# A change to a kernel

A Trainium2 kernel in Tile. Each change is traced through the code before it is run; then its result is given, and at the end why.

## The inputs

From the reference program:

~~~python
D_MODEL = 1024
BATCH = 1
SEQ = 1024
DEPTH = 2
DEC_BATCH = 8
DEC_SEQ = 8
PAST_LEN = 256
PAGE_SIZE = 128
N_A_LAYERS = DEPTH // 2
N_B_LAYERS = DEPTH - N_A_LAYERS
SSM_GROUP = 16
N_GROUPS = D_MODEL // SSM_GROUP
SSM_STATE = 64
SSM_CHUNK = 128
DT_MIN = 1e-3
DT_MAX = 1e-1
N_HEADS = 8
HEAD_DIM = 64
V_DIM = 2 * HEAD_DIM
QK_WIDTH = N_HEADS * 2 * HEAD_DIM
V_WIDTH = N_HEADS * V_DIM
D_FF = 2816
CONV_W = 3
Q_BLOCK = 128
NORM_EPS = 1e-6
kernel_name = 'yoco_s5_diffattn_convffn_step'
~~~

The reference program's inputs, by name, type and shape:

~~~text
x_prompt: float32 [1, 1024, 1024]
x_sample: float32 [8, 8, 1024]
state_ssm_re: float32 [1, 8, 64, 64]
state_ssm_im: float32 [1, 8, 64, 64]
state_conv: float32 [2, 8, 2, 5632]
cache_k: float32 [20, 128, 8, 128]
cache_v: float32 [20, 128, 8, 128]
page_table: int32 [8, 2]
a_pre_g: float32 [1, 1024]
a_post_g: float32 [1, 1024]
ssm_lam_re: float32 [1, 64, 64]
ssm_lam_im: float32 [1, 64, 64]
ssm_log_dt: float32 [1, 64]
ssm_b_re: float32 [1, 64, 64, 16]
ssm_b_im: float32 [1, 64, 64, 16]
ssm_c_re: float32 [1, 64, 16, 64]
ssm_c_im: float32 [1, 64, 16, 64]
ssm_d: float32 [1, 1024]
glu_w: float32 [1, 1024, 2048]
kv_norm_g: float32 [1024]
w_k: float32 [1024, 1024]
w_v: float32 [1024, 1024]
b_pre_g: float32 [1, 1024]
b_post_g: float32 [1, 1024]
w_q: float32 [1, 1024, 1024]
lam_q1: float32 [1, 64]
lam_k1: float32 [1, 64]
lam_q2: float32 [1, 64]
lam_k2: float32 [1, 64]
sub_g: float32 [1, 128]
w_o: float32 [1, 1024, 1024]
f_pre_g: float32 [2, 1024]
f_post_g: float32 [2, 1024]
w_up: float32 [2, 1024, 5632]
conv_w: float32 [2, 3, 5632]
conv_b: float32 [2, 5632]
w_down: float32 [2, 2816, 1024]
~~~

## The kernel

This version passes the check below. Parts that the changes do not touch are left out, as marked.

~~~python
import math
from contextlib import ExitStack
import concourse.bass as bass
import concourse.tile as tile
from concourse import mybir
from concourse.bass import ds, ts
from concourse.masks import make_identity
from concourse._compat import with_exitstack
F32 = mybir.dt.float32
BF16 = mybir.dt.bfloat16
F32R = mybir.dt.float32r
I32 = mybir.dt.int32
AF = mybir.ActivationFunctionType
ALU = mybir.AluOpType
AX = mybir.AxisListType
PSUM = bass.MemoryType.PSUM
DRAM = bass.MemoryType.DRAM
P = 128
D = 1024
KT = D // P
SEQ = 1024
NB = 8
NQ = 8
TS = NB * NQ
T = SEQ + TS
NTT = SEQ // P
G = 64
C = 16
S = 64
L = 8
NCH = SEQ // L
NU = NCH + NB
FF = 2816
F2 = 2 * FF
NF = FF // P
NH = 8
HD = 64
VD = 128
PAST = 256
EPS = 1e-6
LAM_INIT = 0.8 - 0.6 * math.exp(-0.3 * 1)
MAGIC = 12582912.0
RSQ_MAGIC = float(0x5F3759DF - (1 << 22) - (1 << 30))
TWO_PI = 6.283185
HALF_PI = 1.5707963
TG = SEQ + 10 * NB
def bc(ap, axis, n):
    a = ap.unsqueeze(axis)
    shp = list(a.shape)
    shp[axis] = n
    return a.broadcast_to(shp)
def consts():
    import numpy as np
    r = np.arange(P)
    h, j, q = r // 16, (r // 8) % 2, r % 8
    rows = np.stack([8.0 * 2.0 ** -(h + 1.0), q, j == 0, j == 1], axis=1).astype(np.float32)
    sel = ((h * NQ + q)[:, None] == np.arange(NH * NQ)[None, :]).astype(np.float32)
    return {"c_rows": rows, "c_sel": sel}
@with_exitstack
def trunk_kernel(ctx, tc, I, O):
    nc = tc.nc
    V = nc.vector
    A = nc.scalar
    PE = nc.tensor
    GP = nc.gpsimd
    uid = [0]
    def nm(s):
        uid[0] += 1
        return f"{s}_{uid[0]}"
    cpool = ctx.enter_context(tc.tile_pool(name="cpool", bufs=1))
    pspool = ctx.enter_context(tc.tile_pool(name="pspool", bufs=1, space=PSUM))
    dpool = ctx.enter_context(tc.tile_pool(name="dpool", bufs=1, space=DRAM))
    xpool = ctx.enter_context(tc.tile_pool(name="xpool", bufs=1, side="right"))
    def psum(tag="mm"):
        return pspool.tile([P, 512], F32, tag=tag, name=nm(tag), bufs=5 if tag == "mm" else 3)
    def psum_t():
        return psum("tr")
    def ctile(shape, tag, dtype=F32):
        return cpool.tile(shape, dtype, tag=tag, name=tag)
# ... lines 80 to 83 left out
    x1d = dpool.tile([T, D], F32, tag="x1d", name="x1d")
    zsd = dpool.tile([24, 96, P], F32, tag="zsd", name="zsd")
    def flat(t, n=512):
        return t[:, 0:n]
    def rstd_from(pool, ss, n, parts, tag, n_mean=D, bufs=None, pre=None):
        kw = {"bufs": bufs} if bufs else {}
        v = pool.tile([P, n], F32, tag=tag + "v", name=nm("rv"), **kw)
        s = pool.tile([P, n], F32, tag=tag + "s", name=nm("rs"), **kw)
        r = pool.tile([P, n], F32, tag=tag + "r", name=nm("rr"), **kw)
# ... lines 93 to 106 left out
    xh = xpool.tile([P, KT, T], F32R, tag="xT_hi", name="xT_hi")
    xl = xpool.tile([P, KT, T], F32R, tag="xT_lo", name="xT_lo")
    def split_evac(hi_ap, lo_ap, ps_ap, scale=None):
        if scale is None:
            A.copy(hi_ap, ps_ap)
            V.tensor_tensor(lo_ap, ps_ap, hi_ap.bitcast(F32), ALU.subtract)
        else:
            A.mul(hi_ap, ps_ap, scale)
            V.scalar_tensor_tensor(lo_ap, ps_ap, scale, hi_ap.bitcast(F32), op0=ALU.mult, op1=ALU.subtract)
    def pexp(pool, out, x, shape, tag):
        def pt(shp, t, dtype=F32):
            return pool.tile(shp, dtype, tag=t, name=nm(t))
# ... lines 119 to 124 left out
        V.tensor_scalar(n, xc, 1.4426950408889634, MAGIC, op0=ALU.mult, op1=ALU.add)
        V.tensor_scalar(n, n, MAGIC, None, op0=ALU.subtract)
# ... lines 127 to 131 left out
        V.tensor_scalar(p2, n, 127.0, 8388608.0, op0=ALU.add, op1=ALU.mult)
        V.scalar_tensor_tensor(out, q, 1.0, p2.bitcast(F32), op0=ALU.add, op1=ALU.mult)
    def s5(then):
        with ExitStack() as c5:
            c5l = ExitStack()
            small = c5.enter_context(tc.tile_pool(name="s5small", bufs=1, side="right"))
            keep = c5l.enter_context(tc.tile_pool(name="s5keep", bufs=1))
            def kt_(shape, tag):
                return (keep if tag in ("Dt", "Yt") else small).tile(shape, F32, tag=tag, name=tag)
            xp = I["x_prompt"][0].rearrange("(k j) d -> k j d", j=L)
            xq = I["x_sample"]
            xsd = dpool.tile([TS, D], F32, tag="xsd", name="xsd")
            def smp(w):
                gw = P // NB * C
                return xsd[:, w * gw : (w + 1) * gw].rearrange("(b j) (g c) -> g b j c", j=L, c=C)
# ... lines 147 to 153 left out
            PH = kt_([P, 4, 8], "PH")
# ... lines 155 to 161 left out
            with tc.tile_pool(name="s5prep", bufs=1, reuse_waits="tile") as pr:
                def pt(shape, tag, dtype=F32):
                    return pr.tile(shape, dtype, tag=tag, name=tag)
# ... lines 165 to 179 left out
                xj = [pr.tile([P, D], F32, tag="xj", name=nm("xj"), bufs=4) for _ in range(4)]
# ... lines 181 to 191 left out
                for j in range(L):
                    if j >= 4:
                        xj.append(pr.tile([P, D], F32, tag="xj", name=nm("xj"), bufs=4))
# ... lines 195 to 246 left out
                R = pt([G, 10, S], "R")
# ... lines 248 to 284 left out
                NT = pt([G, 4, L, 2, S], "NT")
# ... lines 286 to 304 left out
                EX = pt([G, 4, 2, S], "EX")
# ... lines 306 to 362 left out
            bp = c5l.enter_context(tc.tile_pool(name="s5blk", bufs=2, reuse_waits="tile"))
            up = c5l.enter_context(tc.tile_pool(name="s5unit", bufs=2, reuse_waits="tile"))
            BG = 8
            NBK = G // BG
            NE = NCH + 1
# ... lines 368 to 370 left out
            def bt_(tag, bufs=None):
                return bp.tile([P, BG, P], F32, tag=tag, name=nm(tag), **({"bufs": bufs} if bufs else {}))
            M1s = [bt_(f"M1{i}", 1) for i in range(2)]
            Rs = [up.tile([P, 3, NE], F32, tag=f"R{i}", name=f"R{i}", bufs=1) for i in range(3)]
# ... lines 375 to 406 left out
            def load(b):
                zk = bp.tile([P, L, P], F32, tag="zk", name=nm("zk"), bufs=3)
                nc.sync.dma_start(zk, xp[:, :, b * P : (b + 1) * P])
                blocks[b] = [zk]
            def scale(b):
                xg = bt_("xg")
                zk = blocks[b][0]
                blocks[b].append(xg)
                for j in range(L):
                    A.mul(v4(xg)[:, :, j], zk[:, j].rearrange("p (g c) -> p g c", c=C), rs[:, j : j + 1])
                    if j % 4 == 3:
                        yield
            def tables(b):
                gs = slice(b * BG, (b + 1) * BG)
                def tb(w):
                    return Dt[:, w, :, gs].rearrange("p j g -> p g j").unsqueeze(3).broadcast_to([P, BG, L, C])
                def yb(w):
                    return Yt[:, w, gs].unsqueeze(2).broadcast_to([P, BG, L, C])
# ... lines 425 to 440 left out
            def lags(b):
# ... lines 442 to 451 left out
                dd = bp.tile([C, BG, C], F32, tag="dd", name=nm("dd"), bufs=1)
# ... lines 453 to 457 left out
            def ut(tag, w=P, bufs=2):
                return up.tile([P, 3, w], F32, tag=tag, name=nm(tag), bufs=bufs)
# ... lines 460 to 479 left out
            def states(k):
                b, u0, nu = units[k]
                U, M2, za = live[k]
                ps, pw = psum(), psum()
                for i in range(nu):
                    PE.matmul(ps[:, i * NU : (i + 1) * NU], M2[:, i, 0:P], U[:, i], start=True, stop=True)
                for i in range(nu):
                    PE.matmul(pw[:, i * P : (i + 1) * P], M2[:, i, 64 : 64 + P], U[:, i, NB:NU], start=True, stop=True)
                live[k] = U, za, ps, pw
            def factors(k):
                g0, nu = units[k][0] * BG + units[k][1], units[k][2]
                A.copy(Rs[k % 3][:, 0:nu, 1:NCH], bc(r8[:, g0 : g0 + nu], 2, NCH - 1))
            def scan(k):
                b, u0, nu = units[k]
                U, za, ps, pw = live[k]
                R = Rs[k % 3]
# ... lines 496 to 506 left out
                E = ut("E", NE)
# ... lines 508 to 533 left out
            def gelu(k):
                b, u0, nu = units[k]
                zk, ps = blocks[b][0], live.pop(k)
                A.activation(zk[:, :, u0 * C : (u0 + nu) * C].rearrange("p t (u c) -> p u t c", c=C),
                             ps[:, 0 : nu * P].rearrange("p (u t c) -> p u t c", t=L, c=C),
                             AF.Gelu_apprx_tanh)
                zs = up.tile([P, P], F32, tag="zs", name=nm("zs"))
                A.activation(zs[0 : 32 * nu], ps[0 : 32 * nu, 3 * P : 4 * P], AF.Gelu_apprx_tanh)
                nc.sync.dma_start(zsd[k, 0 : 32 * nu], zs[0 : 32 * nu])
            def z_out(b):
                zk = blocks.pop(b)[0]
                pz = [psum_t(), psum()]
                for jh in range(2):
# ... lines 547 to 559 left out
            with tc.manual_schedule():
                def run(*gs):
                    for g in gs:
                        next(g, None)
# ... lines 564 to 575 left out
                for k in range(-1, nun):
                    b, i = k // 3, k % 3
                    if k + 2 < nun:
                        turn(k + 2)
                    zo = z_out(b - 1) if i == b % 2 and b > 0 else iter(())
                    run(zo)
                    if k >= 0:
                        out(k)
                    if i == 1 and b + 1 < NBK:
                        lag = lags(b + 1)
                        run(lag)
# ... lines 587 to 593 left out
                    if k + 2 < nun:
                        factors(k + 2)
                    if i == b % 2 and b > 0 and b + 2 < NBK:
                        load(b + 2)
                    if i == 1 and b + 1 < NBK:
                        run(lag)
                        if b + 2 < NBK:
                            tab = tables(b + 2)
                            run(tab)
                            if b % 2 == 0:
                                ang = angles(b // 2 + 1)
                                run(ang)
                    if i == 2 and b + 2 < NBK:
                        sca = scale(b + 2)
                        run(sca, tab)
                        if b % 2 == 0:
                            run(ang)
                    if i == 0 and b + 1 < NBK:
                        run(sca, tab)
                for _ in z_out(NBK - 1):
# ... lines 614 to 621 left out
            wim = ps[0:G, S:P]
            q = slice(0, G)
            V.tensor_tensor(fs[:, 0], wre, lf[q, 0], ALU.mult)
            V.tensor_tensor(ft[:, 0], wim, lf[q, 1], ALU.mult)
# ... lines 626 to 637 left out
            lre = bc(l4[:, 0], 1, 4)
            lim = bc(l4[:, 1], 1, 4)
            V.tensor_tensor(gs_[:, 0], pv[:, :, 0], lre, ALU.mult)
            V.tensor_tensor(gt_[:, 0], pv[:, :, 1], lim, ALU.mult)
            V.tensor_tensor(gs_[:, 1], pv[:, :, 0], lim, ALU.mult)
            V.tensor_tensor(gt_[:, 1], pv[:, :, 1], lre, ALU.mult)
            V.tensor_tensor(gs_[:, 0], gs_[:, 0], gt_[:, 0], ALU.subtract)
            V.tensor_tensor(gs_[:, 1], gs_[:, 1], gt_[:, 1], ALU.add)
            for s, o in enumerate(("ssm_re_sample", "ssm_im_sample")):
                nc.sync.dma_start(O[o][0].rearrange("(q b) g p -> (b g) q p", b=2), gs_[:, s])
    wstack = ExitStack()
    pools = {}
    ORDER = [NTT] + list(range(NTT))
    ORDER_U = [0, 3, 1, 4, 2, 5, 6, NTT, 7]
    ORDER_O = [NTT, 0, 3, 1, 4, 2, 5, 6, 7]
    def open_w():
        pools["w"] = wstack.enter_context(tc.tile_pool(name="wpool", bufs=1, reuse_waits="tile"))
    def open_dense():
        if "w" not in pools:
            open_w()
        pools["ph"] = wstack.enter_context(tc.tile_pool(name="phase", bufs=1, reuse_waits="tile"))
    def close_dense():
        wstack.close()
        pools.clear()
    NWX = 11
    def wslot(name, dtype=F32):
        c = pools["wc"] = (pools.get("wc", -1) + 1) % NWX
        return pools["w"].tile([P, 1024], dtype, tag=f"wx{c}", name=nm(name), bufs=1)
    def load_w(parts, gains=None):
        wp = pools["w"]
        raw = wp.tile([P, 1024], F32, tag="raw", name=nm("raw"), bufs=2)
        hi, lo = wslot("whi", F32R), wslot("wlo", F32R)
        for view, src in parts:
            nc.sync.dma_start(view(raw), src)
        if gains is not None:
            n = gains.shape[1]
            rv = raw.rearrange("p (n w) -> p n w", n=n)
# ... lines 675 to 678 left out
    NACC, NGR = 14, 5
    def slot(tag, shape=None, dtype=F32):
        al = {"gx": "acc", "post": "acc", "junk": "gr"}
        shp, bufs = {"acc": ([P, 2 + SEQ + NB * 10], NACC), "gx": ([P, 4, 2 * P], NACC), "gr": ([P, 512], NGR),
                     "xr": ([P, D], 2), "junk": ([P, D], NGR), "post": ([P, D], NACC),
                     "cvo": ([P, 4, 18], 2), "cpar": ([P, 2 * NF, 20], 1), "ss": ([P, 1], 4)}[tag]
        tag = al.get(tag, tag)
        return pools["ph"].tile(shape or shp, dtype, tag=tag, name=nm(tag), bufs=bufs)
    def mm3(out, lh, ll, rh, rl, start, stop, skip=False):
        kw = {"skip_group_check": True} if skip else {}
        PE.matmul(out, lh, rh, start=start, stop=False, **kw)
        PE.matmul(out, lh, rl, start=False, stop=False, **kw)
        PE.matmul(out, ll, rh, start=False, stop=stop, **kw)
    def tokens(tt):
        return (tt * P, P) if tt < NTT else (SEQ, TS)
    def row_bcast(src):
        t = slot("post")
        nc.sync.dma_start(t, src.partition_broadcast(P))
        return t
    def square_sum(y, n):
        junk = slot("junk", dtype=BF16)
        ss = slot("ss")
        A.activation(junk[0:n, 0 : y.shape[1]], y, AF.Square, accum_out=ss[0:n])
        return ss[0:n]
    def rms_rstd(t, n):
        return rstd_from(pools["ph"], square_sum(t, n), 1, n, "n1", bufs=4)
    sums = {}
    def part(y, tt, post, cs):
        n = tokens(tt)[1]
        ss = square_sum(y[:, cs], n)
        if tt in sums:
            p = sums[tt]
            V.scalar_tensor_tensor(p, ss, -0.5 / D, p, op0=ALU.mult, op1=ALU.add)
        else:
            p = sums[tt] = pools["ph"].tile([P, 1], F32, tag=f"pre{tt}", name=nm("pre"), bufs=1)[0:n]
            V.tensor_scalar(p, ss, -0.5 / D, -0.5 * EPS, op0=ALU.mult, op1=ALU.add)
        V.tensor_tensor(y[:, cs], y[:, cs], post[0:n, cs], ALU.mult)
    def tail_a(y, tt, post, xsrc, xdst, last=False, rest=slice(0, D)):
        t0, n = tokens(tt)
        xr = slot("xr")
        nc.sync.dma_start(xr[0:n], xsrc(tt))
        halves = (slice(512, D), slice(0, 512)) if last else (slice(0, D),)
        ss = square_sum(y[:, rest], n)
        for hs in halves if last else (rest,):
            V.tensor_tensor(y[:, hs], y[:, hs], post[0:n, hs], ALU.mult)
        r = rstd_from(pools["ph"], ss, 1, n, "n1", bufs=4, pre=sums.pop(tt, None))
        for hs in halves:
            V.scalar_tensor_tensor(y[:, hs], y[:, hs], r[0:n], xr[0:n, hs], op0=ALU.mult, op1=ALU.add)
            nc.sync.dma_start(xdst(tt)[:, hs], y[:, hs])
    def tail_n(y, tt, gain=None):
        n = tokens(tt)[1]
        r = rms_rstd(y, n)
        if gain is None:
            A.mul(y, y, r[0:n])
        else:
            V.scalar_tensor_tensor(y, y, r[0:n], gain[0:n], op0=ALU.mult, op1=ALU.mult)
    def transposed(y, n):
        ps = psum_t()
        m = y.shape[1] // P
        for c in range(m):
            PE.transpose(ps[:, c * n : (c + 1) * n], y[:, c * P : (c + 1) * P], ident[0:n, 0:n])
        return ps[:, 0 : m * n].rearrange("p (c t) -> p c t", c=m)
    def tail_b(y, tt, scale=None):
        t0, n = tokens(tt)
        for h in range(2):
            split_evac(xh[:, 4 * h : 4 * h + 4, t0 : t0 + n], xl[:, 4 * h : 4 * h + 4, t0 : t0 + n],
                       transposed(y[:, 512 * h : 512 * h + 512], n), scale)
    HT = 384
    class Combos:
        def __init__(self):
            self.tiles = [slot("acc", [P, 3, HT], F32R) for _ in range(8)]
        def view(self, s, part, kt, n=1):
            t, a = divmod(4 * s + kt, 3)
            return self.tiles[4 * part + t][:, a : a + n]
        def rhs(self, s, kt):
            return [self.view(s, part, kt)[:, 0] for part in range(2)]
        def store(self, s, t, c0):
            k = 0
            while k < 4:
                n = min(3 - (4 * s + k) % 3, 4 - k)
                hi, lo = [self.view(s, part, k, n)[:, :, c0 : c0 + P] for part in range(2)]
                split_evac(hi, lo, t[:, k : k + n])
                k += n
        def pair(self, ya, yb, tt):
            t0 = tt * P
            tr = lambda y: transposed(y, P)
            t1, t2, t3, t4 = [slot("gr") for _ in range(4)]
            a, b = slice(0, 512), slice(512, D)
            V.tensor_tensor(t1, yb[:, a], ya[:, a], ALU.subtract)
            V.tensor_tensor(t3, yb[:, b], yb[:, a], ALU.subtract)
            V.tensor_tensor(t2, yb[:, b], t1, ALU.subtract)
            V.tensor_tensor(t4, ya[:, b], t2, ALU.subtract)
            split_evac(xh[:, 0:4, t0 : t0 + P], xl[:, 0:4, t0 : t0 + P], tr(t1))
            split_evac(xh[:, 4:8, t0 : t0 + P], xl[:, 4:8, t0 : t0 + P], tr(yb[:, b]))
            for s, t in enumerate((t2, t3, t4)):
                self.store(s, tr(t), t0 - HT)
    class Tail:
        def __init__(self):
            self.n, self.q, self.combos, self.gain, self.lag = [], [], None, None, 2
        def add(self, y, tt, *a, **kw):
            tail_a(y, tt, *a, **kw)
            self.norm()
            self.n.append((y, tt))
            if len(self.q) > self.lag:
                self.pop()
        def norm(self):
            for a in self.n:
                tail_n(*a, self.gain)
            self.q += self.n
            self.n = []
        def pop(self):
            if self.q:
                y, tt = self.q.pop(0)
                if self.combos and HT <= tt * P < 2 * HT:
                    self.combos.pair(self.first, y, tt)
                else:
                    tail_b(y, tt)
                    self.first = y
    tail = Tail()
    def x_in(tt):
        t0, n = tokens(tt)
        return I["x_prompt"][0, t0 : t0 + n] if tt < NTT else I["x_sample"].rearrange("b q d -> (b q) d")
    def x_out(tt):
        t0, n = tokens(tt)
        return O["y_prompt"][0, t0 : t0 + n] if tt < NTT else O["y_sample"].rearrange("b q d -> (b q) d")
    def x_scr(buf):
        def f(tt):
            t0, n = tokens(tt)
            return buf[t0 : t0 + n]
        return f
    def sample_pair(t=None):
        t = slot("gx", [P, KT, 2 * TS], F32R) if t is None else t
        A.copy(t[:, :, 0:TS], xh[:, :, SEQ:T].bitcast(F32))
        V.tensor_copy(t[:, :, TS : 2 * TS], xl[:, :, SEQ:T].bitcast(F32))
        return t
    def tok_mm(tt, units, xsx):
        t0, n = tokens(tt)
        ps = psum()
        for kt in range(KT):
            wh, wl = (u[:, kt % 2] for u in units[kt // 2])
            if n == P:
                mm3(ps, xh[:, kt, t0 : t0 + n], xl[:, kt, t0 : t0 + n], wh, wl, kt == 0, kt == KT - 1)
            else:
                PE.matmul(ps, xsx[:, kt], wh, start=kt == 0, stop=False)
                PE.matmul(ps, xsx[:, kt], wl, start=False, stop=kt == KT - 1)
        return ps
    def half_units(wsrc, half, gains=lambda k2: None):
        wv = wsrc.rearrange("(kt p) f -> p kt f", p=P)
        u3 = lambda t: t.rearrange("p (k f) -> p k f", f=512)
        hs = slice(half * 512, half * 512 + 512)
        units = []
        for k2 in range(KT // 2):
            hi, lo = load_w([(u3, wv[:, 2 * k2 : 2 * k2 + 2, hs])], gains(k2))
            units.append((u3(hi), u3(lo)))
        return units
    def fold_sample(dst, ps, t=None):
        t = slot("gr") if t is None else t
        A.copy(t[0:TS], ps[TS : 2 * TS])
        V.tensor_tensor(dst, ps[0:TS], t[0:TS], ALU.add)
    def glu_units(q):
        wv = I["glu_w"][0].rearrange("(kt p) f -> p kt f", p=P)
        u4 = lambda t: t.rearrange("p (k s f) -> p k s f", k=2, s=2)
        u3 = lambda t: t.rearrange("p (k f) -> p k f", k=2)
        us = []
        for k2 in range(KT // 2):
            hi, lo = load_w([(lambda r, s=s: u4(r)[:, :, s],
                              wv[:, 2 * k2 : 2 * k2 + 2, s * D + q * 256 : s * D + (q + 1) * 256])
                             for s in range(2)])
            us.append((u3(hi), u3(lo)))
        return us
    def glu(ws):
        zt = slot("acc")[0:TS, 0:D]
        zv = zt.rearrange("r (b g c) -> r b g c", g=8, c=16)
        for u in range(3):
            for j in range(min(3, 8 - 3 * u)):
                zs = zsd.rearrange("(b u) r w -> u r b w", u=3)[u, 32 * j : 32 * j + NB]
                nc.sync.dma_start(zv[:, :, 3 * u + j], zs.rearrange("s b (t c) -> (s t) b c", c=16))
        post = row_bcast(I["a_post_g"][0])
        tail.gain = row_bcast(I["f_pre_g"][0])
        ao = {}
        early, late = ORDER_U[:5], ORDER_U[5:]
        for q, tts, end in ((0, ORDER_U, ()), (1, ORDER_U, ()), (2, early, ()), (3, ORDER_U, early), (2, late, late)):
            if q or end:
                ws = glu_units(q)
            qs_ = slice(q * 256, (q + 1) * 256)
            for tt in tts:
                n = tokens(tt)[1]
                if q == 0:
                    ao[tt] = slot("acc")
                    if tt == ORDER_U[4]:
                        tail_b(zt, NTT)
                        xsx = sample_pair()
                ps = tok_mm(tt, ws, None if n == P else xsx)
                if n < P:
                    g = slot("gr")[0:n]
                    fold_sample(g, ps)
                else:
                    g = ps
                sg = slot("gr")
                A.activation(sg[0:n, 0:256], g[:, 256:512], AF.Sigmoid)
                V.tensor_tensor(ao[tt][0:n, qs_], g[:, 0:256], sg[0:n, 0:256], ALU.mult)
                y = ao[tt][0:n, 0:D]
                if tt in end:
                    if tt == 0:
                        tail.combos = Combos()
                    tail.add(y, tt, post, x_in, x_scr(x1d), rest=qs_)
                else:
                    part(y, tt, post, qs_)
            if q == 0:
                conv_params(0)
                lam_column(cpool)
        tail.norm()
    NPAR = 20
    NCV = 18
    LORD = (NTT, 0, 2, 4, 6)
    def conv_params(i):
        cpar = slot("cpar")
        pools["cpar"] = cpar
        for q in range(6):
            fq = min(8, 2 * NF - 8 * q)
            fs = slice(q * 8 * P, (q * 8 + fq) * P)
            rows = slot("xr")
            nc.sync.dma_start(rows[0:3, 0 : fq * P], I["conv_w"][i, :, fs])
            nc.sync.dma_start(rows[3:4, 0 : fq * P], I["conv_b"][i : i + 1, fs])
            nc.sync.dma_start(rows[4:NPAR, 0 : fq * P],
                                I["state_conv"][i].rearrange("b r f -> (b r) f")[:, fs])
            ps = psum_t()
            for f in range(fq):
                PE.transpose(ps[:, f * NPAR : (f + 1) * NPAR], rows[0:NPAR, f * P : (f + 1) * P],
                             ident[0:NPAR, 0:NPAR])
            V.tensor_copy(cpar[:, q * 8 : q * 8 + fq], ps[:, 0 : fq * NPAR].rearrange("p (f r) -> p f r", r=NPAR))
    def ffn_up(i, down):
        cp = pools["cpar"]
        tail.gain = None
        wv = I["w_up"][i].rearrange("(kt p) f -> p kt f", p=P)
        u3 = lambda t: t.rearrange("p (k f) -> p k f", f=P)
        st, cvos = {}, {}
        cb = tail.combos
        def inputs(f):
            raws, hbs = [], []
            for s in range(2):
                raw = pools["w"].tile([P, 1024], F32, tag="raw", name=nm("raw"), bufs=2)
# ... lines 921 to 929 left out
            V.tensor_tensor(s4, a12, s2, ALU.subtract)
            ws = []
            for r in (raws[0], s12, s34, raws[1]):
                hi, lo = u3(wslot("whi", F32R)), u3(wslot("wlo", F32R))
                split_evac(hi, lo, r)
                ws.append((hi, lo))
            for s in range(2):
                hb = slot("acc")
                hs = hb[:, 2 + SEQ :].rearrange("p (b r) -> p b r", r=10)
                GP.memset(hb[:, 0:2], 0.0)
                GP.tensor_copy(hs[:, :, 0:2], cp[:, s * NF + f, 4:NPAR].rearrange("p (b r) -> p b r", r=2))
                hbs.append(hb)
            st[f] = ws, hbs, []
        def prod(ps, w, k0, rhs, start):
            for k in range(4):
                rh, rl = rhs(k)
                mm3(ps[:, 0:HT], w[0][:, k0 + k], w[1][:, k0 + k], rh, rl, start and k == 0, k == 3, True)
        def x(k0, t0):
            return lambda k: (xh[:, k0 + k, t0 : t0 + HT], xl[:, k0 + k, t0 : t0 + HT])
        NAHEAD = 1
        def first(f):
            (wg, w12, w34, wv_), (hg, hv), _ = st[f]
            lo, hi = slice(2, 2 + HT), slice(2 + HT, 2 + 2 * HT)
            p1, p2, p3 = psum(), psum(), psum()
            v1, v2, v3 = [t[:, 0:HT] for t in (p1, p2, p3)]
# ... lines 955 to 975 left out
            yield
        def rest(f, s):
            ws, hbs, _ = st[f]
            hi, lo = ws[3 * s]
            hb = hbs[s]
            n0, wd = 2 * HT, T - 2 * HT
            hs = hb[:, 2 + SEQ :].rearrange("p (b r) -> p b r", r=10)
            ps = psum()
            for kt in range(KT):
                mm3(ps[:, 0:wd], hi[:, kt], lo[:, kt], xh[:, kt, n0:T], xl[:, kt, n0:T], kt == 0, kt == KT - 1)
            wp = SEQ - n0
            A.copy(hb[:, 2 + n0 : 2 + SEQ], ps[:, 0:wp])
            A.copy(hs[:, :, 2:10], ps[:, wp:wd].rearrange("p (b q) -> p b q", q=NQ))
        def conv(f, s):
            _, hbs, hcs = st[f]
            if s == 0 and f % 2 == 0:
                cvos[f] = slot("cvo")
            cvo = cvos[f - f % 2]
            ft = s * NF + f
            hb = hbs[s]
            hs = hb[:, 2 + SEQ :].rearrange("p (b r) -> p b r", r=10)
            hc = slot("acc")[:, 0:TG]
            A.activation(hc, hb[:, 2 : 2 + TG], AF.Identity, bias=cp[:, ft, 3:4], scale=cp[:, ft, 2:3])
# ... lines 999 to 1042 left out
        tail.combos = None
    class Down:
        WOP = ("b11", "t1", "t2", "b21", "b22", "t3", "t4")
        AOP = {"b11": 0, "b21": 1, "t4": 2, "t1": 3, "t2": 4, "t3": 5, "b22": 6}
# ... lines 1047 to 1061 left out
        def weights(self, c):
# ... lines 1063 to 1070 left out
            for e in range(2):
                raw = [pools["w"].tile([P, 1024], F32, tag="raw", name=nm("raw"), bufs=2) for _ in range(2)]
# ... lines 1073 to 1092 left out
        def load(self, c, n=99):
            if c < len(self.plan):
                if c not in self.loads:
                    self.loads[c] = self.weights(c)
                for _ in range(n):
                    if next(self.loads[c], 0) == 0:
                        break
        def piece(self):
            self.np = (self.np + 1) % 10
            return self.pc[self.np] if self.np < 7 else slot("acc", dtype=F32R)[:, 0:896]
        def upto(self, k):
            while self.staged <= min(k, len(self.steps) - 1):
                self.stage(self.staged)
                self.staged += 1
# ... lines 1107 to 1150 left out
        def begin(self):
            self.load(0)
            self.upto(1)
    def ffn_down(dn, i, xsrc, xdst, norm):
        acc = {}
        post = [None]
        nch = len(dn.plan)
        def done(tt):
            n = tokens(tt)[1]
            y = acc[tt][0:n, 0:D]
            if n < P:
                u = slot("xr")
                A.copy(u[0:n], acc[tt][n : 2 * n, 0:D])
                V.tensor_tensor(y, y, u[0:n], ALU.add)
            if norm:
                tail.add(y, tt, post[0], xsrc, xdst)
            else:
                tail_a(y, tt, post[0], xsrc, xdst, tt == NTT - 1)
# ... lines 1169 to 1192 left out
        def add(tt, h, ps):
            a = acc[tt][:, h * 512 : (h + 1) * 512]
            V.tensor_tensor(a, ps, a, ALU.add)
        def sample(k, c):
            gx, ws = dn.gx.pop(k), dn.ws[c]
            def prod(ps, o, w, start):
                for e in range(2):
                    for j in range(2):
                        PE.matmul(ps, gx[:, 2 * e + o, 0 : 2 * TS], ws[e, w][j], start=start and e + j == 0,
                                  stop=e + j == 2, skip_group_check=True)
# ... lines 1203 to 1212 left out
            def prod(ps, w, start):
                for e in range(2):
                    (ah, al), (wh, wl) = gx[e], ws[e, w]
                    o = dn.AOP[w]
                    mm3(ps, ah[:, o], al[:, o], wh, wl, start and e == 0, e == 1, True)
# ... lines 1218 to 1241 left out
        rest, ends = [], []
        def flush():
            while rest:
                g, cn = rest.pop()
                next(g)
                dn.load(cn, 1)
        def finish():
            while ends:
                done(ends.pop(0))
        for k, (c, tt) in enumerate(dn.steps):
# ... lines 1252 to 1287 left out
    def lam_column(lp):
        for t, src in ((kvgc, I["kv_norm_g"]), (bpgc, I["b_pre_g"][0])):
            g = slot("gr")
            nc.sync.dma_start(g[:, 0:KT], src.rearrange("(kt p) -> p kt", p=P))
            A.copy(t, g[:, 0:KT])
        pr_ = lp.tile([P, 2], F32, tag="lpr", name="lpr")
        for k in range(2):
            t = slot("gr")
            a, b = t[:, 0:HD], t[:, HD : 2 * HD]
            nc.sync.dma_start(a, I[f"lam_q{k + 1}"][0].partition_broadcast(P))
            nc.sync.dma_start(b, I[f"lam_k{k + 1}"][0].partition_broadcast(P))
            V.tensor_tensor(a, a, b, ALU.mult)
            V.tensor_reduce(pr_[:, k : k + 1], a, AX.X, ALU.add)
        e = lp.tile([P, 2], F32, tag="le", name="le")
        pexp(lp, e, pr_, [P, 2], "lx")
        V.tensor_tensor(nlam, e[:, 1:2], e[:, 0:1], ALU.subtract)
        V.tensor_scalar(nlam, nlam, -LAM_INIT, None, op0=ALU.add)
        g = slot("gr")
        nc.sync.dma_start(g[:, 0:1], I["sub_g"][0].rearrange("(e o) -> e o", o=1))
        V.tensor_scalar(sgc, g[:, 0:1], 1.0 - LAM_INIT, None, op0=ALU.mult)
    NK = PAST + NQ
    class Samples:
        def __init__(self, pool):
            self.pool = pool
            t = self.t = lambda shape, tag, bufs=1: pool.tile(shape, F32, tag=tag, name=nm(tag), bufs=bufs)
# ... lines 1313 to 1328 left out
            self.pgt = pool.tile([1, NB * 2], I32, tag="pgt", name="pgt", bufs=1)
# ... lines 1330 to 1346 left out
        def new_keys(self):
            ks = slot("acc")[0:TS, 0:D]
            nc.sync.dma_start(ks, kd[SEQ:T])
            self.ksT = slot("cpar", [P, NH, TS])
            ps = psum_t()
            for h in range(NH):
                PE.transpose(ps[:, h * TS : (h + 1) * TS], ks[:, h * P : (h + 1) * P], ident[0:TS, 0:TS])
            V.tensor_copy(self.ksT, ps.rearrange("p (h t) -> p h t", t=TS))
        def page(self, cache, b, n):
            t = slot("acc")
            pg = nc.sync.value_load(self.pgt[0:1, 2 * b + n : 2 * b + n + 1], min_val=0,
                                    max_val=I["cache_k"].shape[0] - 1)
            nc.sync.dma_start(t[:, 0:D], I[cache][ds(pg, 1)].rearrange("o p h e -> (o p) (h e)"))
            return t
# ... lines 1361 to 1391 left out
        def weights(self, b):
            st, cb = self.st.pop(b)
            ps = psum_t()
            for n in range(3):
                w = min(P, NK - n * P)
                PE.matmul(ps[0:w, n * TS : (n + 1) * TS], st[:, n * P : n * P + w], cb, start=True, stop=True)
            if b % 4 == 0:
                self.wt = slot("xr", [P, 4, 3, TS])
            wt = self.wt[:, b % 4]
            A.copy(wt[:, 0:2], ps[:, 0 : 2 * TS].rearrange("p (n t) -> p n t", t=TS))
            A.copy(wt[0:NQ, 2], ps[0:NQ, 2 * TS : 3 * TS])
            self.w[b] = wt
# ... lines 1404 to 1427 left out
    def kv_proj(sa):
        kvg = lambda k2: kvgc[:, 2 * k2 : 2 * k2 + 2]
        xsx = sample_pair()
# ... lines 1431 to 1438 left out
        def q_steps():
            for half in range(2):
                ps = psum()
                for k2 in range(KT // 2):
                    raw = pools["w"].tile([P, 1024], F32, tag="raw", name=nm("raw"), bufs=2)
# ... lines 1444 to 1491 left out
    def attention():
        with ExitStack() as ca:
            ap1 = ca.enter_context(tc.tile_pool(name="att1", bufs=1, reuse_waits="tile"))
            ap = ca.enter_context(tc.tile_pool(name="att", bufs=1, reuse_waits="tile"))
            def at(shape, tag, bufs=1, dtype=F32, pool=None):
                return (pool or ap).tile(shape, dtype, tag=tag, name=nm(tag), bufs=bufs)
            wq = I["w_q"][0].rearrange("(kt p) f -> p kt f", p=P)
            heads = {}
            QY = (1, 3, 5)
            def bias(h):
                tb = at([P, SEQ], "tb", 2, pool=ap1)
                if h == 0:
                    GP.iota(tb, pattern=[[4, SEQ]], base=-4 * (SEQ - P), channel_multiplier=-4,
                            allow_small_or_imprecise_dtypes=True)
                    GP.affine_select(tb[:, SEQ - P :], tb[:, SEQ - P :], pattern=[[-1, P]], compare_op=ALU.is_ge,
                                     fill=-1e32, base=0, channel_multiplier=1)
                else:
                    GP.tensor_scalar(tb, heads[h - 1]["tb"], 0.5, None, op0=ALU.mult)
                return tb
            def values_in(h):
                v = heads[h]["v"] = at([P, NTT, VD], f"v{h % 2}")
                (nc.sync if h else GP).dma_start(v, vd[0:SEQ, h * P : (h + 1) * P].rearrange("(n p) e -> p n e", p=P))
            def prep(h):
                hc = slice(h * P, (h + 1) * P)
                H = heads[h] = {}
# ... lines 1517 to 1560 left out
            def row_in(tt):
                t0, n = tokens(tt)
                e = D if tt == NTT else D - 2 * P
                rows[tt] = at([P, D], ("kr", "row")[tt % 2])
                nc.sync.dma_start(rows[tt][0:n, 0:e], od[t0 : t0 + n, 0:e])
            def row_T(tt):
                t = rows.pop(tt)
                if tt < NTT:
                    for h in (NH - 2, NH - 1):
                        A.copy(t[:, h * P : (h + 1) * P], heads[h]["oh"][:, tt])
                tail_b(t[0 : tokens(tt)[1]], tt, sgc)
            us = []
            def o_weights(k2):
                wv = I["w_o"][0].rearrange("(kt p) f -> p kt f", p=P)
                tags = (("qwh", "qwl"), ("kh00", "kh10"), ("kl00", "kl10"), ("qx00", "qx10"))[k2]
                raw = at([P, 2, 512], "qraw")
                hi, lo = [at([P, 2, 512], t, 1, F32R) for t in tags]
                nc.sync.dma_start(raw, wv[:, 2 * k2 : 2 * k2 + 2, 0:512])
                A.copy(hi, raw)
                (GP if k2 < OWG else V).tensor_tensor(lo, raw, hi.bitcast(F32), ALU.subtract)
                us.append((hi, lo))
            def o_half(tt, us, xsx):
                t0, n = tokens(tt)
                ps = tok_mm(tt, us, xsx)
                o = at([P, 512], "oo", 2)
                if n == P:
                    A.copy(o, ps)
                else:
                    fold_sample(o[0:n], ps, at([P, 512], "oo", 2))
                (GP if tt in OL else nc.scalar).dma_start(yod[t0 : t0 + n], o[0:n])
            def stage_a(h, i):
                H = heads[h]
# ... lines 1593 to 1595 left out
                S_ = [at([P, SEQ], f"S{j}", 4) for j in range(2)]
# ... lines 1597 to 1612 left out
            def stage_b(h, i, S_, sl, mid=None):
                H = heads[h]
                nk = (i + 1) * P
                rl, cc = at([P, 2], "rl", 3), at([P, 1], "cc", 3)
                V.reciprocal(rl, sl)
                V.scalar_tensor_tensor(cc, sl[:, 0:1], rl[:, 1:2], nlam, op0=ALU.mult, op1=ALU.mult)
                V.scalar_tensor_tensor(S_[0][:, 0:nk], S_[1][:, 0:nk], cc, S_[0][:, 0:nk],
                                       op0=ALU.mult, op1=ALU.add)
                po = psum()
                for kb0 in range(0, i + 1, 4):
                    nb = min(4, i + 1 - kb0)
                    wt = at([P, 4, P], "wt", 3)
                    ps = psum_t()
                    for b in range(nb):
                        PE.transpose(ps[:, b * P : (b + 1) * P], S_[0][:, (kb0 + b) * P : (kb0 + b + 1) * P], ident)
                    A.copy(wt[:, 0:nb], ps[:, 0 : nb * P].rearrange("p (b q) -> p b q", q=P))
                    if mid is not None and kb0 == 0:
                        mid()
                    for b in range(nb):
                        kb = kb0 + b
                        PE.matmul(po[:, 0:VD], wt[:, b], H["v"][:, kb], start=kb == 0, stop=kb == i)
                oh = H["oh"][:, i]
                A.mul(oh, po[:, 0:VD], rl[:, 0:1])
                oj = at([P, VD], "oj", 2, BF16)
                A.activation(oj, oh, AF.Square, accum_out=H["ss"][:, i : i + 1])
                if h == NH - 1:
                    r = rstd_from(ap, H["ss"][:, i : i + 1], 1, P, "n1", n_mean=VD, bufs=2)
                    V.tensor_scalar(oh, oh, r, None, op0=ALU.mult)
                elif i == QORD[-1]:
                    r = rstd_from(ap, H["ss"], NTT, P, "no", n_mean=VD)
                    V.tensor_tensor(H["oh"], H["oh"], bc(r, 2, VD), ALU.mult)
                    if h < NH - 2:
                        nc.sync.dma_start(od[0:SEQ, h * P : (h + 1) * P].rearrange("(n p) e -> p n e", p=P),
                                          H["oh"])
            for _ in prep(0):
                pass
            LA = 3
            OL = (0,)
            OWG = 4
            OWN = (-3, -2, -1, 0)
            STEPS = [0, 1, 1, 2, 2, 3, 3, 4, 4, 4]
            steps = {}
            QORD = [0, 1, 2, 3, 4, 5, 6, 7]
            items = [(h, QORD[i] if h < NH - 1 else NTT - 1 - i) for h in range(NH) for i in range(NTT)]
            live = {}
            for n in range(-LA, len(items)):
                if n + LA < len(items):
                    live[n + LA] = stage_a(*items[n + LA])
                for hn in range(1, NH):
                    for _ in range(STEPS.count(n - NTT * (hn - 1)) if n > -LA else sum(x <= n - NTT * (hn - 1) for x in STEPS)):
                        if hn not in steps:
                            steps[hn] = prep(hn)
                        next(steps[hn], None)
# ... lines 1666 to 1673 left out
                if n % NTT == 0:
                    heads[h]["ss"] = at([P, NTT], "sso", 2)
                    heads[h]["oh"] = at([P, NTT, VD], "oh", 2)
                if n == (NH - 1) * NTT:
                    row_in(NTT)
                    row_in(NTT - 1)
                if h < NH - 1:
                    stage_b(h, i, *live.pop(n))
                elif i == NTT - 1:
                    row_T(NTT)
                    row_in(i - 1)
                    stage_b(h, i, *live.pop(n))
                else:
                    def mid():
                        if i == NTT - 2:
                            o_half(NTT, us, sample_pair(at([P, KT, 2 * TS], "v0", 1, F32R)))
                        else:
                            o_half(i + 2, us, None)
                    stage_b(h, i, *live.pop(n), mid)
                    row_T(i + 1)
                    if i:
                        row_in(i - 1)
            o_half(1, us, None)
            row_T(0)
            o_half(0, us, None)
    def o_proj():
        ws = half_units(I["w_o"][0], 1)
        post = row_bcast(I["b_post_g"][0])
        tail.gain, tail.lag = row_bcast(I["f_pre_g"][1]), 1
        conv_params(1)
        xsx = sample_pair()
        for tt in ORDER_O:
            if tt == 0:
                tail.combos = Combos()
            t0, n = tokens(tt)
            y = slot("acc")
            nc.sync.dma_start(y[0:n, 0:512], yod[t0 : t0 + n])
            ps = tok_mm(tt, ws, xsx)
            if n == P:
                A.copy(y[:, 512:D], ps)
            else:
                fold_sample(y[0:n, 512:D], ps)
            tail.add(y[0:n, 0:D], tt, post, x_scr(x2d), x_scr(x3d))
        tail.norm()
    dtile = lambda name, shape: dpool.tile(shape, F32, tag=name, name=name)
    x2d = dtile("x2d", [T, D])
    gd = dtile("gd", [NF, P, TG])
    x3d = dtile("x3d", [T, D])
    kd = dtile("kd", [T, D])
    vd = dtile("vd", [T, D])
    od = dtile("od", [T, D])
    yod = dtile("yod", [T, 512])
    kvgc = ctile([P, KT], "kvg")
    bpgc = ctile([P, KT], "bpg")
    nlam = ctile([P, 1], "nlam")
    sgc = ctile([P, 1], "sgc")
    first = {}
    def glu_first():
        open_w()
        first["ws"] = glu_units(0)
    s5(glu_first)
    open_dense()
    glu(first["ws"])
    down = Down(0)
    ffn_up(0, down)
    ffn_down(down, 0, x_scr(x1d), x_scr(x2d), True)
    with tc.tile_pool(name="satt", bufs=1, reuse_waits="tile") as sp:
        kv_proj(Samples(sp))
# ... lines 1742 to 1746 left out
    ffn_up(1, down)
    ffn_down(down, 1, x_scr(x3d), x_out, False)
    close_dense()
_INS = ["x_prompt", "x_sample", "state_ssm_re", "state_ssm_im", "state_conv", "cache_k", "cache_v", "page_table",
        "a_pre_g", "a_post_g", "ssm_lam_re", "ssm_lam_im", "ssm_log_dt", "ssm_b_re", "ssm_b_im", "ssm_c_re",
        "ssm_c_im", "ssm_d", "glu_w", "kv_norm_g", "w_k", "w_v", "b_pre_g", "b_post_g", "w_q", "lam_q1", "lam_k1",
        "lam_q2", "lam_k2", "sub_g", "w_o", "f_pre_g", "f_post_g", "w_up", "conv_w", "conv_b", "w_down"]
_OUTS = [("y_prompt", (1, SEQ, D)), ("y_sample", (NB, NQ, D)), ("ssm_re_prompt", (1, 1, G, S)),
         ("ssm_im_prompt", (1, 1, G, S)), ("conv_prompt", (2, 1, 2, F2)), ("k_prompt", (1, SEQ, NH, VD)),
         ("v_prompt", (1, SEQ, NH, VD)), ("ssm_re_sample", (1, NB, G, S)), ("ssm_im_sample", (1, NB, G, S)),
         ("conv_sample", (2, NB, 2, F2)), ("k_sample", (NB, NQ, NH, VD)), ("v_sample", (NB, NQ, NH, VD))]
def kernel(**inputs):
# ... lines 1759 to 1762 left out
    arrays, I, O = {}, {}, {}
    for name, a in [(n, inputs[n]) for n in _INS] + list(consts().items()):
        a = np.ascontiguousarray(a)
        arrays[f"in_{name}_dram"] = a
        I[name] = nc.dram_tensor(f"in_{name}_dram", a.shape, mybir.dt.from_np(a.dtype), kind="ExternalInput").ap()
    for name, shape in _OUTS:
        O[name] = nc.dram_tensor(f"out_{name}_dram", shape, F32, kind="ExternalOutput").ap()
# ... lines 1770 to 1774 left out
~~~

## The check

Each version is built for the chip and then run in the instruction-level simulator with its race detector on. The run must end, and the outputs must be finite and agree with the reference within bounds. A version can fail by a data race, a semaphore race, a deadlock, NaN or inf, wrong values, a read of memory that it has not written, or a refusal by the build. The simulator fills memory that was never written with NaN and refuses most reads of bytes that still belong to an earlier tile. Tile gives a tile its slot at its first write; tiles of one tag take their slots in the order in which the code first writes them, while other ready work may be reordered; a deadlock over slots is found when the kernel is built. The race detector takes semaphore waits and drains, with what follows from them, as order. Queue order serves between TensorE's matmuls and transposes, except in the row-tile case below; on another engine it does not order a compute instruction's write after an earlier compute instruction's read, whatever the distance. It also counts as data races, when nothing orders them, two engines on one PSUM bank and 32-partition quadrant, reads included; two matmuls from different row tiles of one tiling mode into one bank and quadrant; and two Pool instructions in which different Q7 cores both read or both write the same 16 partitions, the cores being counted from each operand's start partition. A wait on an engine's compute instruction covers its earlier compute instructions. Most reads of SBUF or PSUM bytes last written under another tensor's name are refused, padding included.

## Change 1, to the kernel above

~~~diff
--- before.py
+++ after.py
@@ -650,6 +650,7 @@
     ORDER = [NTT] + list(range(NTT))
     ORDER_U = [0, 3, 1, 4, 2, 5, 6, NTT, 7]
     ORDER_O = [NTT, 0, 3, 1, 4, 2, 5, 6, 7]
+    EARLY_O = ORDER_O[:5]
     def open_w():
         pools["w"] = wstack.enter_context(tc.tile_pool(name="wpool", bufs=1, reuse_waits="tile"))
     def open_dense():
@@ -856,12 +857,11 @@
         post = row_bcast(I["a_post_g"][0])
         tail.gain = row_bcast(I["f_pre_g"][0])
         ao = {}
-        early, late = ORDER_U[:5], ORDER_U[5:]
-        for q, tts, end in ((0, ORDER_U, ()), (1, ORDER_U, ()), (2, early, ()), (3, ORDER_U, early), (2, late, late)):
-            if q or end:
+        for q in range(4):
+            if q:
                 ws = glu_units(q)
             qs_ = slice(q * 256, (q + 1) * 256)
-            for tt in tts:
+            for tt in ORDER_U:
                 n = tokens(tt)[1]
                 if q == 0:
                     ao[tt] = slot("acc")
@@ -877,13 +877,11 @@
                 sg = slot("gr")
                 A.activation(sg[0:n, 0:256], g[:, 256:512], AF.Sigmoid)
                 V.tensor_tensor(ao[tt][0:n, qs_], g[:, 0:256], sg[0:n, 0:256], ALU.mult)
-                y = ao[tt][0:n, 0:D]
-                if tt in end:
+                if q == 3:
                     if tt == 0:
                         tail.combos = Combos()
-                    tail.add(y, tt, post, x_in, x_scr(x1d), rest=qs_)
-                else:
-                    part(y, tt, post, qs_)
+                    y = ao[tt][0:n, 0:D]
+                    tail.add(y, tt, post, x_in, x_scr(x1d))
             if q == 0:
                 conv_params(0)
                 lam_column(cpool)
@@ -1687,7 +1685,7 @@
                     def mid():
                         if i == NTT - 2:
                             o_half(NTT, us, sample_pair(at([P, KT, 2 * TS], "v0", 1, F32R)))
-                        else:
+                        elif i + 2 in EARLY_O:
                             o_half(i + 2, us, None)
                     stage_b(h, i, *live.pop(n), mid)
                     row_T(i + 1)
@@ -1702,18 +1700,30 @@
         tail.gain, tail.lag = row_bcast(I["f_pre_g"][1]), 1
         conv_params(1)
         xsx = sample_pair()
-        for tt in ORDER_O:
-            if tt == 0:
-                tail.combos = Combos()
-            t0, n = tokens(tt)
-            y = slot("acc")
-            nc.sync.dma_start(y[0:n, 0:512], yod[t0 : t0 + n])
-            ps = tok_mm(tt, ws, xsx)
-            if n == P:
-                A.copy(y[:, 512:D], ps)
-            else:
-                fold_sample(y[0:n, 512:D], ps)
-            tail.add(y[0:n, 0:D], tt, post, x_scr(x2d), x_scr(x3d))
+        ys = {}
+        for half, tts in ((1, ORDER_O), (0, ORDER_O[5:])):
+            if half == 0:
+                ws = half_units(I["w_o"][0], 0)
+            hs = slice(512 * half, 512 * half + 512)
+            for tt in tts:
+                if tt == 0:
+                    tail.combos = Combos()
+                t0, n = tokens(tt)
+                if half:
+                    ys[tt] = slot("acc")
+                y = ys[tt][0:n, 0:D]
+                if tt in EARLY_O:
+                    nc.sync.dma_start(y[:, 0:512], yod[t0 : t0 + n])
+                    part(y, tt, post, slice(0, 512))
+                ps = tok_mm(tt, ws, xsx)
+                if n == P:
+                    A.copy(y[:, hs], ps)
+                else:
+                    fold_sample(y[:, hs], ps)
+                if half and tt not in EARLY_O:
+                    part(y, tt, post, hs)
+                else:
+                    tail.add(y, tt, post, x_scr(x2d), x_scr(x3d), rest=hs)
         tail.norm()
     dtile = lambda name, shape: dpool.tile(shape, F32, tag=name, name=name)
     x2d = dtile("x2d", [T, D])
~~~

### Trace

1. The hunks, in order.
- Hunk 1 adds `EARLY_O = ORDER_O[:5]` = [8, 0, 3, 1, 4] (`NTT` = 8). No buffer.
- Hunk 2, `glu`: the five passes become `for q in range(4)` over all of `ORDER_U`; `glu_units(q)` is loaded for q = 1, 2, 3. Touches tags `wx*`, `raw`, `acc`.
- Hunk 3, `glu`: the `part` calls go; `tail.add(y, tt, post, x_in, x_scr(x1d))` runs at q = 3 for all nine tiles with the default `rest`. Touches `acc`, `gr`/`junk`, `ss`, `xr`, `x1d`, `xh`/`xl`.
- Hunk 4, `mid`: `o_half(i + 2, ...)` only when `i + 2 in EARLY_O`. Touches `yod`, `oo`, PSUM `mm`.
- Hunk 5, `o_proj`: half 1 over nine tiles, half 0 over `ORDER_O[5:]` = [2, 5, 6, 7] with a second `half_units`; new `part` calls. Touches `acc`, `pre{tt}`, `wx*`, `yod`, `xh`/`xl`.

2. Arithmetic of `glu`. Without `part`, `sums` is empty, so `pre=sums.pop(tt, None)` is None. `rest=slice(0, D)` makes `square_sum(y[:, rest], n)` cover all 1024 columns and `V.tensor_tensor(y[:, hs], y[:, hs], post[0:n, hs], ...)` scale them once. All four `qs_` slices of `ao[tt]` are written by q = 0..3 before `tail.add`. The body of `rstd_from` is left out; `pre=None` is its declared default and `rms_rstd` calls it so. `junk` is [P, 1024] bf16, 2 KiB, the size of `gr`.

3. Does a `tail.pop` overwrite `xh[tt]` before the last `tok_mm(tt)`? A tile enters `tail.n` only after its q = 3 `tok_mm`. `pair` for tile 3 writes `xh` columns 384:512 only, plus the combos; `tail_b(y, 0)` writes columns 0:128. Each is that tile's own range, already read for the last time. `xsx` is a copy made at q = 0.

4. `acc` slots in `glu` (`NACC` = 14; `post` and `gx` alias `acc`). Written before q = 3: `zt`, `post`, `tail.gain`, `ao` of 0, 3, 1, 4, 2, `xsx`, `ao` of 5, 6, 8, 7: 13 tiles. `zt` is last read by `tail_b(zt, NTT)`, so 12 are held and 2 are free. The eight `Combos` tiles take slots at first write and are kept for `ffn_up` (`cb = tail.combos`).

5. Run q = 3 with `lag` = 2. `add` does `tail_a`, `norm`, append, and pops when `len(self.q) > 2`.
- add(0): q = []. add(3): q = [0]. add(1): q = [0, 3].
- add(4): q = [0, 3, 1], pop 0: `tail_b`, `self.first = y`. `ao[0]` is still read by the pair.
- add(2): pop 3: `pair(ao0, ao3)`.

6. What the first pair writes. `view`: `t, a = divmod(4 * s + kt, 3)`, tile `4 * part + t`.
- s = 0: k = 0, n = 3 gives tiles 0, 4; k = 3, n = 1 gives tiles 1, 5.
- s = 1: k = 0, n = 2 gives tiles 1, 5; k = 2, n = 2 gives 2, 6.
- s = 2: k = 0, n = 1 gives 2, 6; k = 1, n = 3 gives 3, 7.
All eight tiles are first written in this pair. `ao0` and `ao3` are last read by t1..t4 and `tr(yb[:, b])`, so they free early: 4 slots for tiles 0, 4, 1, 5. Tiles 2, 6, 3, 7 need four more.

7. How did the passing version find them? Its count before the end pass is the same 12 live, and its pass `(3, ORDER_U, early)` also pops 3 at add(2). After that, tiles 5, 6, 8, 7 ran only `part`; then q = 2 late: add(5) pops 1, add(6) pops 4, add(8) pops 2 and releases `xsx`, add(7) pops 5. So the passing code met the same shortage at the same point, and the later tiles released slots while the combo stores were held back. The new pass has the same pop sequence with less work between. The stalled stores hold `tr` PSUM tiles (3 bufs) and possibly `gr` slots. t2, t3, t4 free their `gr` slot once transposed; `tr(t2)` completes, `tr(t3)` holds one `tr` slot, `tr(t4)` a second, and one remains. With it, `tail_b(ao1)` and pair(1, 4) proceed as far as freeing `ao1`, `ao4`; `tok_mm(8)` frees `xsx`. Two freed slots let tiles 2 and 6 be written, releasing `tr(t3)`. In pair(1, 4): `tr(t1)` and `tr(yb[:, b])` pass one at a time through the free slot before its stores, so `ao1` and `ao4` free. Then `tr(t4)` writes 2, 6 and needs 3, 7; the second pair's `tr(t2)` (tiles 0, 1, 4, 5) completes, its `tr(t3)` completes, its `tr(t4)` stalls: two `tr` slots held, one free. `xsx` frees on `mm` and `gr` alone, and `tail_b(ao2)` plus pair(2, 5) free `ao2`, `ao5` through the third slot. No cycle in `glu`.

8. `yod` writers and readers. With `mid`: i = 6 writes tile 8; i = 5, 4, 3, 0 (tiles 7, 6, 5, 2) now skip; i = 2, 1 write tiles 4, 3; tiles 1 and 0 follow the loop. Written: {8, 4, 3, 1, 0}, exactly `EARLY_O`, the only tiles read by `nc.sync.dma_start(y[:, 0:512], yod[...])`. `row_T` still runs for every tile.

9. Arithmetic of `o_proj`. Early tile: `part` on 0:512, then `tail.add(rest=512:1024)`. Late tile: half 1 writes and `part`s 512:1024; half 0 writes 0:512 and adds with `rest=0:512`. Each half is squared before scaling and scaled once. `half_units(w_o, 0)` takes columns 0:512 as `o_weights` did. `xh` for 2, 5, 6, 7 is rewritten only at their pops, after their half-0 `tok_mm`.

10. Pops with `lag` = 1. add(8), add(0): none. add(3): pop 8. add(1): pop 0. add(4): pop 3, pair(0, 3). Half 0: add(2): pop 1; add(5): pop 4, pair(1, 4); add(6): pop 2; add(7): pop 5, pair(2, 5). Pairing is unchanged.

11. `acc` slots in `o_proj`, in first-write order: `post`, `gain`, `xsx`, y8, y0, y3, y1, y4, eight combos, y2, y5, y6, y7. At the pair: `xsx`, y8, y0, y3 free; `post`, `gain`, y1, y4 live; with eight combos that is 12. y2 and y5 make 14. y6 needs a release. `post` is read by the adds of 6 and 7; `gain` likewise; combos stay. y1 is read by `tail_b(y1)` at add(2) and by pair(1, 4) at add(5). Those need only `tail_n` of 1 and 4, `tr` and `gr`, not y6 by data.

12. Can that work run ahead of y6? `part(y6)` calls `square_sum`, which takes `slot("junk")`, tag `gr`; it reads y6. The t1..t4 tiles of pair(1, 4) are `slot("gr")`, written in code after `junk` of `part(y6)` and `part(y7)`. Tiles of one tag are first written in code order. So t1 follows `junk` of y6, which needs y6 written, which needs an `acc` slot, which needs y1 or y4 released, which needs `V.tensor_tensor(t1, yb[:, a], ya[:, a], ...)`. y2 and y5 free only at pair(2, 5), later still. The cycle is closed.

13. Recheck step 7 under that rule. In `glu`, later `gr` and `tr` tiles follow tiles already written (t1..t4, `tr(t4)`), and no new `acc` tile besides combos is asked for; the finding stands. Step 11's count: 2 + 2 + 8 + 2 = 14 = `NACC`, y6 the fifteenth, assuming nothing older is live; anything older only tightens it.

14. Weighing. Values, `yod` coverage and `xh` ordering close. The `acc`/`gr` cycle at y6 in `o_proj` rests on slot counts and first-write order, holds on every schedule, and is met at build. Forecast: deadlock over slots.

Verdict before the run: it deadlocks (chance of passing: 10 in 100).

### Result

The version deadlocked.

~~~text
DeadlockException: Deadlock detected!
Tile xr_3339_18445 (needed by I-18446, InstDMACopy from kernel.py::720) is waiting for a slot of tag 'xr' of pool 'phase' (bufs=2); all of that tag's slots are held by xr_3304_18262, xr_3318_18336.
Tile acc_3281_18146 (needed by I-18172, InstTensorCopy from kernel.py::1720) is waiting for a slot of tag 'acc' of pool 'phase' (bufs=14); all of that tag's slots are held by acc_3158_17588, acc_3159_17590, acc_3186_17723, acc_3187_17724, acc_3188_17725, acc_3189_17726, acc_3190_17727, acc_3191_17728, acc_3192_17729, acc_3193_17730, acc_3228_17881, acc_3246_17963, acc_3271_18080, acc_3276_18113.
Tile raw_3404_18841 (needed by I-18842, InstDMACopy from kernel.py::920) is waiting for a slot of tag 'raw' of pool 'wpool' (bufs=2); all of that tag's slots are held by raw_3378_18617, raw_3379_18619.
If the tiles on a line above must be live at the same time, raise bufs= for their tag or give some of them another tag.
  line 1780, in kernel: with tile.TileContext(nc, schedule_with_timeline_sim=True) as tc:
~~~

## Trying a fix

Steps 11 and 12 found it: acc_3281_18146 is y6, and its fourteen holders are post, gain, eight combos, y1, y4, y2 and y5. The pops that release y1 and y4 must be coded before the late half-1 `part` calls.

~~~diff
--- before.py
+++ after.py
@@ -1725,4 +1725,8 @@
                 else:
                     tail.add(y, tt, post, x_scr(x2d), x_scr(x3d), rest=hs)
+                if tt == EARLY_O[-1]:
+                    tail.norm()
+                    while tail.q:
+                        tail.pop()
         tail.norm()
     dtile = lambda name, shape: dpool.tile(shape, F32, tag=name, name=name)
~~~

After add(4) the queue [1, 4] drains, so pair(1, 4) takes its `gr` tiles before `part` of 2. Then `post`, `gain`, eight combos and y2, y5, y6, y7 make exactly 14. The later pops still pair 2 with 5 and leave [6, 7] for `ffn_up`, as before. `xh` of 1 and 4 has no reader left. The exact fit and left-out `ffn_up` lines are the risks; a pass is likely. Chance of passing: 85 in 100.

The patched version passed the check.

The run confirms that the build now orders the program and that the outputs agree; it was not run on a chip. "must be coded before the late half-1 `part` calls" asks too much: ahead of `part` for tile 6 is enough, so by the same rule a drain after tile 5's half 1 is another place, though that version was not run. The patch cures the slot cycle, and gives up the lag of tiles 1 and 4 behind the late half-1 matmuls.

## Why change 1 failed

The deciding rule comes from the check's description: tiles of one tag are first written in code order. The message does not print the `gr` link; it follows from the code. In the original `o_proj` each tile had a single pass, and the `tail.add` of tile 5 ran the `pair` of tiles 1 and 4 before tile 6 asked for a slot.

On a chip. The build stops while the instructions are being ordered, so no program exists and nothing reaches a chip.

The trace in hindsight. Steps 11 and 12 decided it and hold.

Step 13 assumed nothing older was live in `acc`; the holder list leaves no room for an older tile. Step 10 assumed `tail.q` was empty on entry to `o_proj`, which rests on left-out lines; four `ys` holders fit that. Step 2 rested on the unprinted body of `rstd_from`.

Step 7's finding of no cycle in `glu` is borne out by the patched version, which built with that code unchanged. Its run also bears out the values of step 9 and the `yod` coverage of step 8. The trace named no second fault, and the patched version showed none.

To carry over. When a change keeps tiles of a fixed-`bufs` tag alive longer, count the live tiles at each new first write. At the first tile over the limit, check whether the work that frees a slot needs a later tile of the same tag, or a tile of another tag that the code writes after one whose first write needs the waiting tile.
